# A change to a kernel

A Trainium2 kernel in raw Bass. Each change is traced through the code before it is run; then its result is given, and at the end why.

## The inputs

From the reference program:

~~~python
D_MODEL = 2048
BATCH = 1
SEQ = 256
DEPTH = 1
PLE_DIM = 256
GDN_HEADS = 8
GDN_DK = 128
GDN_DV = 128
GDN_CONV = 4
GDN_CHUNK = 64
MOBA_HEADS = 8
MOBA_DH = 128
MOBA_BLOCK = 256
MOBA_TOPK = 3
MOBA_Q_BLOCK = 64
D_FF = -(-8 * D_MODEL // (3 * 256)) * 256
RMS_EPS = 1e-6
GDN_QK_W = GDN_HEADS * GDN_DK
GDN_V_W = GDN_HEADS * GDN_DV
MOBA_W = MOBA_HEADS * MOBA_DH
MIX_W = GDN_V_W + MOBA_W
IN_SPLITS = (GDN_QK_W, GDN_QK_W, GDN_V_W, GDN_V_W, GDN_HEADS, GDN_HEADS, MOBA_W, MOBA_W, MOBA_W)
IN_W = sum(IN_SPLITS)
CONV_W = 2 * GDN_QK_W + GDN_V_W
kernel_name = "hybrid_gdn_moba_parallel_heads"
_drawn_inputs = setup_inputs
def setup_inputs(seed: int = 0) -> dict:
    key = jax.random.key(seed)
    ks = jax.random.split(key, 20)
    f32 = jnp.float32
    nrm = lambda k, shape, s: jax.random.normal(k, shape, f32) * s
    gain = lambda k, shape: 1.0 + 0.02 * jax.random.normal(k, shape, f32)
    dt = jnp.exp(jax.random.uniform(ks[6], (DEPTH, GDN_HEADS), f32, np.log(1e-3), np.log(1e-1)))
    return {
        "x": jax.random.normal(ks[0], (BATCH, SEQ, D_MODEL), f32),
        "p": jax.random.normal(ks[1], (DEPTH, BATCH, SEQ, PLE_DIM), f32),
        "attn_norm": gain(ks[2], (DEPTH, D_MODEL)),
        "w_in": nrm(ks[3], (DEPTH, D_MODEL, IN_W), D_MODEL ** -0.5),
        "conv_w": nrm(ks[4], (DEPTH, CONV_W, GDN_CONV), GDN_CONV ** -0.5),
        "A_log": jnp.log(jax.random.uniform(ks[5], (DEPTH, GDN_HEADS), f32, 1.0, 16.0)),
        "dt_bias": dt + jnp.log(-jnp.expm1(-dt)),
        "gdn_norm": gain(ks[7], (DEPTH, GDN_DV)),
        "q_norm": gain(ks[8], (DEPTH, MOBA_DH)),
        "k_norm": gain(ks[9], (DEPTH, MOBA_DH)),
        "w_o": nrm(ks[10], (DEPTH, MIX_W, D_MODEL), MIX_W ** -0.5),
        "ffn_norm": gain(ks[11], (DEPTH, D_MODEL)),
        "w_gate": nrm(ks[12], (DEPTH, D_MODEL, D_FF), D_MODEL ** -0.5),
        "w_up": nrm(ks[13], (DEPTH, D_MODEL, D_FF), D_MODEL ** -0.5),
        "w_down": nrm(ks[14], (DEPTH, D_FF, D_MODEL), D_FF ** -0.5),
        "ple_norm": gain(ks[15], (DEPTH, D_MODEL)),
        "w_ple_gate": nrm(ks[16], (DEPTH, D_MODEL, D_MODEL), D_MODEL ** -0.5),
        "w_ple_proj": nrm(ks[17], (DEPTH, PLE_DIM, D_MODEL), PLE_DIM ** -0.5),
    }
def setup_inputs(seed=0):
    import zlib
    import numpy as np
    out = dict(_drawn_inputs(seed))
    spreads = {}
    factors = {'attn_norm': 4.014,
     'gdn_norm': 7.059,
     'q_norm': 8.0,
     'k_norm': 8.0,
     'ffn_norm': 12.793,
     'ple_norm': 200.0,
     'p': 8.0,
     'w_ple_gate': 8.0,
     'w_ple_proj': 8.0}
    for name, (base, spread) in spreads.items():
        noise = np.random.default_rng([zlib.crc32(name.encode()), seed]).standard_normal(out[name].shape)
        drawn = base * np.exp(spread * noise) if base else spread * noise
        out[name] = __import__('jax').numpy.asarray(drawn.astype(out[name].dtype))
    for name, factor in factors.items():
        out[name] = (out[name] * factor).astype(out[name].dtype)
    return out
~~~

## The kernel

This version passes the check below. Parts that the changes do not touch are left out, as marked.

~~~python
from contextlib import ExitStack
import concourse.bass as bass
from concourse import mybir
ALU = mybir.AluOpType
ACT = mybir.ActivationFunctionType
AX_X = mybir.AxisListType.X
F32 = mybir.dt.float32
F32R = mybir.dt.float32r
P = 128
TOK = 256
NT = TOK // P
D = 2048
KT = D // P
CB = 512
FF = 5632
HEADS = 8
HG = 4
PLE = 256
CONV = 4
EPS = 1e-6
BANKS = 4
RING = 4
KU = 2
LEAD = 3
CHAN = 3 * HEADS
C_Z, C_BA, C_MOBA = 3 * HEADS * P, 4 * HEADS * P, 4 * HEADS * P + 2 * HEADS
LEVELS = 7
NEG = -1e30
UPB = KT // KU
U_QKV, B_QKV = 0, 0
U_Z, B_Z = U_QKV + 6 * UPB, 6
U_MIX, B_MIX = U_Z + 2 * UPB, 8
U_WO, B_WO = U_MIX + 6 * UPB, 14
FF_A, FF_B = 6, 5
U_GUA, B_GUA = U_WO + 4 * UPB, 18
U_DA, B_DA = U_GUA + FF_A * 2 * UPB, B_GUA + 2 * FF_A
U_GUB, B_GUB = U_DA + 4 * (FF_A * 4 // KU), B_DA + 4
U_DB, B_DB = U_GUB + FF_B * 2 * UPB, B_GUB + 2 * FF_B
U_PP, B_PP = U_DB + 4 * (FF_B * 4 // KU), B_DB + 4
U_PG, B_PG = U_PP + 4, B_PP + 4
UNITS = U_PG + 4 * UPB
assert not any(u % RING for u in (U_QKV, U_Z, U_MIX, U_WO, U_GUA, U_DA, U_GUB, U_DB, U_PP, U_PG))
QKV_BLOCKS = [(kind, half) for half in range(2) for kind in range(3)]
H2 = P // 2
SPLIT_STEPS = {f"{n}{l}" for n in "YZ" for l in range(1, LEVELS - 1)} | {f"TT{LEVELS - 2}"}
TWO_BANKS = SPLIT_STEPS | {"ct"}
LATER = {"c1": "ct", "c0": "ct", "cs": "ct", "cm": "ct", "o_s": "o", "o_n": "o", "m_sq": "mT", "m_n": "mT", "sx": "sc", "sn": "sc"}
def chunk_steps(b):
    steps = ["q_tok", "k_tok", "gcrow", "v_tok", "rest", "gramQ", "gramA", "rest"]
    for l in range(1, LEVELS - 1):
        steps += [f"Y{l}", f"Z{l}"]
    steps += [f"TT{LEVELS - 2}", f"Y{LEVELS - 1}", "ZT"]
    if b % 2:
        steps += ["ks", "u", "qs", "o", "rest", "o_s", "rest", "o_n", "rest", "ogT"]
    else:
        steps += ["u", "S", "o", "rest", "o_s", "rest", "rest", "o_n", "rest", "ogT"]
    return [(s, b) for s in steps]
# ... lines 58 to 115 left out
                last_read[i] = position[{"ct": ("cs", b), "baT": ("ct", 1)}.get(s, (s, b))]
    banks.update({(s, b): banks[LATER[s], b] for s, b in order if s in LATER})
    return first, at, banks
LAST_PIECES = ((0, 0, CB), (1, 0, CB // 2), (1, CB // 2, CB))
def build(nc, A):
    FIRST, AT, BANK_OF = plan()
    with ExitStack() as ctx:
        place = [16512]
        def sb(name, shape, dtype=F32, at=None):
            size = 4
            for n in shape[1:]:
                size *= n
            where = place[0] if at is None else at
            if at is None:
                place[0] += (size + 31) // 32 * 32
            return nc.alloc_sbuf_tensor_at(name, shape, dtype, offset=where)
        def sem(name):
            return ctx.enter_context(nc.semaphore(name))
        def bank(name):
            return ctx.enter_context(nc.psum_tensor(name, [P, CB], F32))
        xT_hi = sb("xT_hi", [P, KT, TOK], F32R)
        xT_lo = sb("xT_lo", [P, KT, TOK], F32R)
        raw = [sb(f"raw{i}", [P, KU, CB]) for i in range(RING)]
        w_hi = [sb(f"w_hi{i}", [P, KU, CB], F32R) for i in range(RING)]
        w_lo = [sb(f"w_lo{i}", [P, KU, CB], F32R) for i in range(RING)]
        mix = place[0]
        KIB = 1024
# ... lines 143 to 149 left out
        G = [{n: sb(f"{n}{c}", [P, HG, P], at=mix + (40 + 12 * c + 2 * i) * KIB) for i, n in enumerate(names)}
# ... lines 151 to 166 left out
        row_a = sb("row_a", [KT, P], at=mix + 28 * KIB)
# ... lines 168 to 184 left out
        ident = sb("ident", [P, P])
        triu = sb("triu", [P, P])
        ones = sb("ones", [P, P])
# ... lines 188 to 192 left out
        NROW = 3 * KT + 3
        rows = sb("rows", [NROW - KT, P])
        gains = sb("gains", [P, NROW + 2])
        G_ATTN, G_FFN, G_PLE, G_GDN, G_Q, G_K = 0, KT, 2 * KT, 3 * KT, 3 * KT + 1, 3 * KT + 2
        G_QS, G_OG = NROW, NROW + 1
# ... lines 198 to 204 left out
        half = sb("half", [P, 2 * HEADS])
# ... lines 206 to 214 left out
        h_s, h_ms, h_rs = ([sb(f"{n}{i}", [P, NT]) for i in range(2)] for n in ("h_s", "h_ms", "h_rs"))
        pair = [[bank(f"pair{i}{t}") for t in range(2)] for i in range(2)]
        bg = [bank(f"bg{i}") for i in range(BANKS)]
        raw_landed = [sem(f"raw_landed{i}") for i in range(RING)]
        hi_ready, lo_ready, unit_used = sem("hi_ready"), sem("lo_ready"), sem("unit_used")
        pair_free = [sem("pair_free0"), sem("pair_free1")]
        bank_full = [sem(f"bank_full{i}") for i in range(BANKS)]
        bank_free = [sem(f"bank_free{i}") for i in range(BANKS)]
        x_landed, p_landed, attn_landed = [sem(f"x_landed{q}") for q in range(4)], sem("p_landed"), sem("attn_landed")
        small_landed, rows_landed, ba_landed = sem("small_landed"), sem("rows_landed"), sem("ba_landed")
        masks_ready, consts_ready, out_landed = sem("masks_ready"), sem("consts_ready"), sem("out_landed")
        x_sq, x_rstd, ba_scaled = [sem("x_sq0"), sem("x_sq1")], sem("x_rstd"), sem("ba_scaled")
        taps_landed = sem("taps_landed")
        k0_hi, k0_lo = sem("k0_hi"), sem("k0_lo")
        gain_s, x_hi, p_hi, ba_hi, ba_lo = sem("gain_s"), sem("x_hi"), sem("p_hi"), sem("ba_hi"), sem("ba_lo")
        tap3, taps, conv_done = sem("tap3"), sem("taps"), sem("conv_done")
        beta_ready, dt_dve, dt_act, g_ready, egc_ready = (
            sem(n) for n in ("beta_ready", "dt_dve", "dt_act", "g_ready", "egc_ready"))
# ... lines 233 to 247 left out
        def where(step):
            i, use = BANK_OF[step]
            return bg[i], i, use
        def wait_full(eng, step):
            _, i, use = where(step)
            eng.wait_ge(bank_full[i], use + 1)
        def wait_read(eng, step):
            _, i, use = where(step)
            eng.wait_ge(bank_free[i], use + 1)
        def read_out(step, instruction):
            instruction.then_inc(bank_free[where(step)[1]], 1)
        def halves(ap):
            return ap[:, 0:HG * H2].rearrange("p (h n) -> p h n", h=HG)
        def over_heads_half(ap):
            return ap.unsqueeze(1).to_broadcast([P, HG, H2])
        def wait_full_both(eng, step, b):
            wait_full(eng, (step, b))
            wait_full(eng, (step + "+", b))
        def heads(ap):
            return ap.rearrange("p (h n) -> p h n", h=HG)
        def over_cols(ap):
            return ap.unsqueeze(2).to_broadcast([P, HG, P])
        def over_heads(ap):
            return ap.unsqueeze(1).to_broadcast([P, HG, P])
        def wait_block(eng, last_unit):
            eng.wait_ge(unit_used, last_unit + 1)
        def wait_pair_read(eng, block):
            eng.wait_ge(pair_free[block % 2], 2 * (block // 2 + 1))
# ... lines 276 to 282 left out
        x_d = A["x"][0].rearrange("(t p) n -> p t n", p=P)
# ... lines 284 to 286 left out
        def _(sp):
            def load(u, j, w, k, col):
                if not isinstance(u, int) or u >= RING:
                    sp.wait_ge(lo_ready, u - (RING - 1))
                sp.dma_start(raw[j % RING][:], w[:, k:k + KU, bass.ds(col, CB)]).then_inc(raw_landed[j % RING], 16)
            def load_x(q):
                cs = slice(q * CB, (q + 1) * CB)
                sp.dma_start(h[:, :, cs], x_d[:, :, cs]).then_inc(x_landed[q], 16)
            sp.dma_start(row_a[:], A["attn_norm"][0].rearrange("(k p) -> k p", p=P)).then_inc(attn_landed, 16)
            load_x(0)
            for j in range(6 * UPB):
                kind, half = QKV_BLOCKS[j // UPB]
                load(U_QKV + j, j, w_in, KU * (j % UPB), kind * HEADS * P + half * CB)
                if j in (1, 2, 3):
                    load_x(j)
                if j == 3:
                    sp.dma_start(tap_rows[:], A["conv_w"][0].rearrange("(m p) j -> m (p j)", p=P)).then_inc(taps_landed, 16)
                    sp.dma_start(rows[0:KT, :], A["ffn_norm"][0].rearrange("(k p) -> k p", p=P)).then_inc(rows_landed, 16)
                    sp.dma_start(rows[KT:2 * KT, :], A["ple_norm"][0].rearrange("(k p) -> k p", p=P)).then_inc(rows_landed, 16)
                    for i, n in enumerate(("gdn_norm", "q_norm", "k_norm")):
                        sp.dma_start(rows[2 * KT + i:2 * KT + i + 1, :], A[n]).then_inc(rows_landed, 16)
                if j == 4:
                    sp.dma_start(wba_raw[:], w_in[:, :, C_BA:C_MOBA]).then_inc(ba_landed, 16)
                if j == 6:
                    sp.dma_start(a_log[:], A["A_log"].to_broadcast([P, HEADS])).then_inc(small_landed, 16)
                    sp.dma_start(dt_b[:], A["dt_bias"].to_broadcast([P, HEADS])).then_inc(small_landed, 16)
                if j == 8:
                    sp.dma_start(p_in[:], A["p"][0, 0].rearrange("(t p) n -> p t n", p=P)).then_inc(p_landed, 16)
            for j in range(2 * UPB):
                load(U_Z + j, j, w_in, KU * (j % UPB), C_Z + j // UPB * CB)
            with sp.Fori(0, 3) as i:
                for j in range(2 * UPB):
                    load(i * (2 * UPB) + (U_MIX + j), j, w_in, KU * (j % UPB), i * (2 * CB) + (C_MOBA + j // UPB * CB))
            for b in range(4):
                for j in range(UPB):
                    load(U_WO + b * UPB + j, j, w_o, KU * j, b * CB)
            for u0, u1, n, at in ((U_GUA, U_DA, FF_A, 0), (U_GUB, U_DB, FF_B, FF_A)):
                with sp.Fori(0, n) as i:
                    for j in range(2 * UPB):
                        w = w_gate if j < UPB else w_up
                        load(i * (2 * UPB) + (u0 + j), j, w, KU * (j % UPB), i * CB + at * CB)
                per = n * 4 // KU
                with sp.Fori(0, 2) as i:
                    for j in range(2 * per):
                        load(i * (2 * per) + (u1 + j), j, w_down, at * 4 + KU * (j % per),
                             i * (2 * CB) + j // per * CB)
            for b in range(4):
                load(U_PP + b, b, w_pp, 0, b * CB)
            with sp.Fori(0, 2) as i:
                for j in range(2 * UPB):
                    load(i * (2 * UPB) + (U_PG + j), j, w_pg, KU * (j % UPB), i * (2 * CB) + j // UPB * CB)
            for b in range(3):
                sp.wait_ge(out_ready, NT * (b + 1))
                sp.dma_start(out_d[:, :, b * CB:(b + 1) * CB], h[:, :, b * CB:(b + 1) * CB]).then_inc(out_landed, 16)
            for n, (t, lo, up) in enumerate(LAST_PIECES):
                sp.wait_ge(out_ready, NT * 3 + n + 1)
                sp.dma_start(out_d[:, t, 3 * CB + lo:3 * CB + up], h[:, t, 3 * CB + lo:3 * CB + up]).then_inc(out_landed, 16)
            sp.wait_ge(out_landed, 16 * (3 + len(LAST_PIECES)))
        @block.gpsimd
        def _(pool):
            g = nc.gpsimd
            n = 0
            def mask(ins):
                nonlocal n
                n += 1
                ins.then_inc(masks_ready, 1)
                pool.wait_ge(masks_ready, n)
            mask(g.memset(half[:], -0.5))
            mask(g.memset(root[:], 0.5))
            mask(g.memset(ones[:], 1.0))
            mask(g.memset(ident[:], 0.0))
            g.affine_select(out=ident[:], in_=ident[:], compare_op=ALU.not_equal, fill=1.0, base=0,
                            pattern=[[-1, P]], channel_multiplier=1).then_inc(consts_ready, 1)
            def rstd(out, mid, ss, scale, eps, done, count):
                g.tensor_scalar(mid, ss, scale, eps, ALU.mult, ALU.add).then_inc(done, 1)
                pool.wait_ge(done, 2 * count + 1)
                g.tensor_tensor(out, mid, half[:, 0:mid.shape[1]], ALU.pow).then_inc(done, 1)
            mask(g.affine_select(out=triu[:], in_=ones[:], compare_op=ALU.is_ge, fill=0.0, base=0,
                                 pattern=[[1, P]], channel_multiplier=-1))
# ... lines 366 to 389 left out
            def post(step, b):
                c, hg = b % 2, b // 2
                B = G[c]
                hs = slice(HG * hg, HG * hg + HG)
                if step == "k_tok":
                    pool.wait_ge(k_mean, b + 1)
                    g.tensor_tensor(k_len[c][:], k_ms[c][:], root[:, 0:HG], ALU.pow).then_inc(len_ready, 1)
                    pool.wait_ge(fac_ready, 2 * (b + 1))
                    pool.wait_ge(q_sum, b + 1)
                    g.tensor_tensor(B["T"][:], over_heads(triu[:]), over_cols(k_fac[c][:]),
                                    ALU.mult).then_inc(ftri_ready, 1)
                elif step == "gcrow":
                    pool.wait_ge(exp_ready, b + 1)
                    pool.wait_ge(ftri_ready, b + 1)
                    g.tensor_tensor(B["Y"][:], B["Y"][:], B["T"][:], ALU.mult).then_inc(decay_ready, 1)
                    if not c:
                        wait_read(pool, ("k_tok", b))
                        pool.wait_ge(decay_ready, b + 1)
                        g.tensor_tensor(B["KD"][:], B["KD"][:], B["Y"][:, :, P - 1:P].to_broadcast([P, HG, P]),
                                        ALU.mult).then_inc(kd_ready, 1)
                elif step == "m_sq":
                    pool.wait_ge(m_mean, b + 1)
                    g.tensor_tensor(m_rs[c][:], m_ms[c][:], half[:, 0:HG], ALU.pow).then_inc(m_rstd, 1)
                elif step == "o_s":
                    pool.wait_ge(o_sum, 2 * (b + 1))
                    g.tensor_tensor(o_rs[c][:], o_ms[c][:], half[:, 0:HG], ALU.pow).then_inc(o_rstd, 1)
# ... lines 416 to 431 left out
        def _(pe):
            mm, tp = nc.tensor.matmul, nc.tensor.transpose
            def use(u):
                pe.wait_ge(lo_ready, u + 1)
            def k_tile(j, kk, hi, lo, banks, first, last):
                wh, wl = w_hi[j % RING][:, kk, :], w_lo[j % RING][:, kk, :]
                for t in range(NT):
                    ts = slice(t * P, t * P + P)
                    mm(banks[t][:], hi[:, ts], wh, start=first, stop=False)
                    mm(banks[t][:], hi[:, ts], wl, start=False, stop=False)
                    m = mm(banks[t][:], lo[:, ts], wh, start=False, stop=last)
                return m
            def k_tile_ba(k, bk):
                o = bk[0:2 * HEADS, 0:TOK]
                mm(o, wba_hi[:, k, :], xT_hi[:, k, :], start=(k == 0), stop=False)
                mm(o, wba_lo[:, k, :], xT_hi[:, k, :], start=False, stop=False)
                return mm(o, wba_hi[:, k, :], xT_lo[:, k, :], start=False, stop=(k == KT - 1))
            def burst(s):
# ... lines 450 to 477 left out
                if step == "gains":
                    pe.wait_ge(rows_landed if b else attn_landed, 16 * 5 if b else 16)
                    if b:
                        last = tp(bk[:, 0:NROW - KT], rows[:], ident[0:NROW - KT, 0:NROW - KT])
                    else:
                        pe.wait_ge(consts_ready, 1)
                        last = tp(bk[:, 0:KT], row_a[:], ident[0:KT, 0:KT])
                elif step in ("x", "hA", "hB"):
                    if step == "x":
                        pe.wait_ge(x_landed[b // 2], 16)
                    elif b % 2 == 0:
                        block = (B_WO if step == "hA" else B_DB) + b // 2
                        wait_pair_read(pe, block)
                    for kk in range(2):
                        for t in range(NT):
                            k = 2 * b + kk
                            last = tp(bk[:, kk * TOK + t * P:kk * TOK + t * P + P], h[:, t, k * P:(k + 1) * P], ident[:])
                elif step == "p":
                    pe.wait_ge(p_landed, 16)
                    for kk in range(2):
                        for t in range(NT):
# ... lines 499 to 554 left out
            def delta(step, b, bh, B, c, hg):
# ... lines 556 to 616 left out
                return last
            def warm_up(count):
                for _ in range(count):
                    mm(pair[1][1][:, 0:P], ones[:], ones[:], start=True, stop=True)
            pe.wait_ge(masks_ready, 3)
            warm_up(5)
            burst(("gains", 0))
            warm_up(3)
            burst(("x", 0))
            burst(("x", 1))
            warm_up(6)
            for n in range(6):
                if n >= 2:
                    wait_pair_read(pe, B_QKV + n - 2)
# ... lines 631 to 633 left out
                    pe.wait_ge(bank_free[i], use_n)
                for j in range(UPB):
                    u = U_QKV + n * UPB + j
                    if u:
                        use(u)
                    for kk in range(KU):
                        k = KU * j + kk
                        if n == 0 and kk == 0:
                            wait_read(pe, ("x", j))
                        if u == 0:
                            pe.wait_ge(lo_ready if kk else k0_lo, 1)
                        last = k_tile(j, kk, xT_hi[:, k, :], xT_lo[:, k, :], pair[n % 2], k == 0, k == KT - 1)
                        if kk == KU - 1:
                            last.then_inc(unit_used, 1)
# ... lines 648 to 672 left out
            def mixed(b, k):
                if b == 0 and k in (0, HG):
                    for c in range(2):
                        wait_read(pe, ("ogT", k // HG * 2 + c))
                if b == 0 and k >= HEADS:
                    wait_read(pe, ("pv", k - HEADS))
                if k < HEADS:
                    return og_hi[:, k, :], og_lo[:, k, :]
                return om_hi[:, k - HEADS, :], om_lo[:, k - HEADS, :]
            straight(U_WO, B_WO, 4, UPB, mixed)
            def turn_act():
                for q in range(2):
                    for kk in range(2):
                        for t in range(NT):
                            cs = slice((2 * q + kk) * P, (2 * q + kk + 1) * P)
                            m = tp(bg[q][:, kk * TOK + t * P:kk * TOK + t * P + P], act_s[t][:, cs], ident[:])
                    m.then_inc(ff_full[q], 1)
# ... lines 690 to 713 left out
                def turn_last():
                    pe.wait_ge(pair_free[1], bd)
                    turn_act()
                def activations(b, k):
                    if b == 0 and k in (0, 4 * (n - 1)):
                        for q in range(2):
                            pe.wait_ge(ff_free[q], n0 + (n if k else n - 1))
                    return actT_hi[:, k, :], actT_lo[:, k, :]
                straight(ud, bd, 4, n * 4 // KU, activations, turn_last)
            def normed(b, k):
                if b == 0 and k in (0, 12):
                    for g in (range(6) if k == 0 else (6, 7)):
                        wait_read(pe, ("hB", g))
                return xT_hi[:, k, :], xT_lo[:, k, :]
# ... lines 728 to 750 left out
        @block.scalar
        def _(act):
            f = nc.scalar.activation
            act.wait_ge(masks_ready, 1)
            f(warm[:], half[:, 0:1], ACT.Square)
            def split(u, j):
                act.wait_ge(raw_landed[j % RING], (u - j % RING) * (16 // RING) + 16)
                if not isinstance(u, int) or u >= RING:
                    act.wait_ge(unit_used, u - (RING - 1))
                f(w_hi[j % RING][:], raw[j % RING][:], ACT.Copy).then_inc(hi_ready, 1)
            def post(step, b):
                bk, i, use_n = where((step, b))
                bh = heads(bk[:])
                c, hg = b % 2, b // 2
                ts = slice(c * P, c * P + P)
                B = G[c]
# ... lines 767 to 772 left out
                elif step == "gains":
                    wait_full(act, s)
                    f(gains[:, KT:NROW], bk[:, 0:NROW - KT], ACT.Copy).then_inc(gain_s, 1)
                    f(gains[:, G_OG:G_OG + 1], bk[:, G_GDN - KT:G_GDN - KT + 1], ACT.Copy,
                      scale=float(P) ** 0.5).then_inc(gain_s, 1)
# ... lines 778 to 780 left out
                elif step in ("x", "hA", "hB"):
                    col = {"x": G_ATTN, "hA": G_FFN, "hB": G_PLE}[step]
                    wait_full(act, s)
                    for kk in range(2):
                        k = 2 * b + kk
                        f(xT_hi[:, k, :], bk[:, kk * TOK:(kk + 1) * TOK], ACT.Copy,
                          scale=gains[:, col + k:col + k + 1]).then_inc(x_hi, 1)
                elif step == "p":
                    wait_full(act, s)
                    f(pT_hi[:].rearrange("p k n -> p (k n)"), bk[:], ACT.Copy).then_inc(p_hi, 1)
                elif step == "taps":
                    wait_full(act, s)
# ... lines 793 to 807 left out
                    wait_full(act, s)
                    f(sc["egc"][:], bk[:, 0:2 * HEADS].rearrange("p (t n) -> p t n", t=NT), ACT.Exp).then_inc(egc_ready, 1)
                elif step == "ct":
                    kind, half = QKV_BLOCKS[b]
                    if b:
                        act.wait_ge(conv_done, 2 * b)
                    else:
                        wait_read(act, ("taps", 0))
                    for m in range(4):
                        t0 = kind * HEADS + 4 * half + m
                        key = ("ct+" if m > 1 else "ct", b)
                        if m % 2 == 0:
                            wait_full(act, key)
                        cs = slice(m % 2 * TOK, (m % 2 + 1) * TOK)
                        f(mn[m // 2][:, cs], where(key)[0][:, cs], ACT.Copy,
                          scale=convw[:, t0 * CONV + CONV - 1:t0 * CONV + CONV]).then_inc(tap3, 1)
                elif step == "cs":
                    for q in range(2):
# ... lines 826 to 886 left out
                elif step == "pv":
                    wait_full(act, s)
                    f(om_hi[:, b, :], bk[:, 0:TOK], ACT.Copy).then_inc(om_hi_ready, 1)
            def pp_end(b):
                wait_block(act, U_PP + b)
                for t in range(NT):
                    f(pp[:, t, b * CB:(b + 1) * CB], pair[(B_PP + b) % 2][t][:], ACT.Copy).then_inc(pair_free[(B_PP + b) % 2], 1)
            def x_square(q):
                act.wait_ge(x_landed[2 * q], 16)
                act.wait_ge(x_landed[2 * q + 1], 16)
                cs = slice(q * (D // 2), (q + 1) * (D // 2))
                f(x_junk[:, cs], h[:, 0, cs], ACT.Square, scale=float(D) ** -0.5,
                  accum_out=x_half[0][:, q:q + 1]).then_inc(x_sq[0], 1)
            post("gains", 0)
            post("x", 0)
            post("x", 1)
            act.wait_ge(raw_landed[0], 16)
            f(w_hi[0][:, 0, :], raw[0][:, 0, :], ACT.Copy).then_inc(k0_hi, 1)
            f(w_hi[0][:, 1, :], raw[0][:, 1, :], ACT.Copy).then_inc(hi_ready, 1)
            split(1, 1)
            def qkv_end(n):
                wait_block(act, U_QKV + n * UPB + UPB - 1)
                if n == 0:
                    act.wait_ge(x_rstd, 4)
                for t in range(NT):
                    f(tq[t][:], pair[n % 2][t][:], ACT.Copy, scale=x_rs[:, t:t + 1]).then_inc(pair_free[n % 2], 1)
            def z_end(b):
                wait_block(act, U_Z + (b + 1) * UPB - 1)
                if b:
                    wait_pair_read(act, B_Z + b - 1)
                else:
                    act.wait_ge(conv_done, 12)
                for t in range(NT):
                    f(sq[t][:], pair[(B_Z + b) % 2][t][:], ACT.Sigmoid, scale=x_rs[:, t:t + 1]).then_inc(z_sig, 1)
            for n in range(6):
                for j in range(UPB):
# ... lines 923 to 927 left out
                    for k in range(2):
                        for s in AT[u][k]:
                            post(*s)
                    if n == 0 and j == UPB - 1:
                        act.wait_ge(ba_landed, 16)
                        f(wba_hi[:], wba_raw[:], ACT.Copy).then_inc(ba_hi, 1)
                    if n == 2 and j in (1, 5):
                        post("ba" if j == 1 else "gc", 0)
# ... lines 936 to 938 left out
            def mix_end(b):
                wait_block(act, U_MIX + b * UPB + UPB - 1)
                n = B_MIX + b
                for t in range(NT):
                    f(mv[:, t, (b - 4) * CB:(b - 3) * CB], pair[n % 2][t][:], ACT.Copy,
                      scale=x_rs[:, t:t + 1]).then_inc(pair_free[n % 2], 1)
            def res_end(last_unit, i, n):
                wait_block(act, last_unit)
                bno = (B_WO if i == 0 else B_DB) + n
                wait_pair_read(act, bno)
                for t in range(NT):
                    f(junk[:], h[:, t, n * CB:(n + 1) * CB], ACT.Square, accum_out=h_ss[i][:, t, n:n + 1]).then_inc(h_sq, 1)
                    act.wait_ge(h_sq, 8 * i + 2 * n + t + 1)
# ... lines 952 to 962 left out
            def turned(n, kt):
                for q in range(2):
                    act.wait_ge(ff_full[q], n + 1)
                    act.wait_ge(h_rstd, 2)
                    f(actT_hi[:, bass.ds(kt + 2 * q, 2), :], bg[q][:].rearrange("p (k n) -> p k n", k=2),
                      ACT.Copy).then_inc(act_hi_ready, 1)
# ... lines 969 to 1028 left out
        def _(dve):
            v = nc.vector
            def split(u, j):
                dve.wait_ge(hi_ready, u + 1)
                v.tensor_tensor(w_lo[j % RING][:], raw[j % RING][:], w_hi[j % RING][:].bitcast(F32),
                                ALU.subtract).then_inc(lo_ready, 1)
            hi_base = {"x": 0, "hA": KT, "hB": 2 * KT}
            def flip(out, tile):
                return v.transpose(out[:].rearrange("p h n -> p (h n)"), tile[:].rearrange("p h n -> p (h n)"))
            def post(step, b):
                bk, i, use_n = where((step, b))
                bh = heads(bk[:])
                c, hg = b % 2, b // 2
                ts = slice(c * P, c * P + P)
                B = G[c]
                hs = slice(HG * hg, HG * hg + HG)
                s = (step, b)
                if step in ("x", "hA", "hB"):
                    col = {"x": G_ATTN, "hA": G_FFN, "hB": G_PLE}[step]
                    dve.wait_ge(x_hi, hi_base[step] + 2 * b + 2)
                    for kk in range(2):
                        k = 2 * b + kk
                        m = v.scalar_tensor_tensor(out=xT_lo[:, k, :], in0=bk[:, kk * TOK:(kk + 1) * TOK],
                                                   scalar=gains[:, col + k:col + k + 1],
                                                   in1=xT_hi[:, k, :].bitcast(F32), op0=ALU.mult, op1=ALU.subtract)
                    read_out(s, m)
                elif step == "p":
                    dve.wait_ge(p_hi, 1)
                    read_out(s, v.tensor_tensor(pT_lo[:].rearrange("p k n -> p (k n)"), bk[:],
# ... lines 1058 to 1082 left out
                    read_out(s, v.tensor_copy(sc["gc"][:], bk[:, 0:2 * HEADS].rearrange("p (t n) -> p t n", t=NT)))
                elif step in ("ct", "c1", "c0"):
                    tap = {"ct": 2, "c1": 1, "c0": 0}[step]
                    kind, half = QKV_BLOCKS[b]
                    sh = CONV - 1 - tap
                    for m in range(4):
                        t0 = kind * HEADS + 4 * half + m
                        if tap == 2:
                            dve.wait_ge(tap3, b * 4 + (m // 2 * 2 + 2))
                        else:
# ... lines 1093 to 1095 left out
                        v.scalar_tensor_tensor(out=o, in0=src, scalar=convw[:, t0 * CONV + tap:t0 * CONV + tap + 1], in1=o,
                                               op0=ALU.mult, op1=ALU.add).then_inc(taps, 1)
                elif step == "cm":
                    kind, half = QKV_BLOCKS[b]
                    for q in range(2):
                        wait_read(dve, ("ct+" if q else "ct", b))
                        t0 = kind * HEADS + 4 * half + 2 * q
                        v.tensor_tensor(ch[:, t0:t0 + 2, :], mn[q][:].rearrange("p (m n) -> p m n", m=2),
                                        sq[q][:].rearrange("p (m n) -> p m n", m=2), ALU.mult).then_inc(conv_done, 1)
                elif step == "q_tok":
# ... lines 1106 to 1225 left out
                elif step == "sn":
# ... lines 1227 to 1230 left out
                    v.tensor_scalar(o[:, 0:P], o[:, 0:P], inv[:, 0:1], None, ALU.mult)
                    v.tensor_scalar(o[:, P:3 * P], o[:, P:3 * P], inv[:, 1:2], None, ALU.mult).then_inc(p_ready, 1)
                elif step == "pv":
                    dve.wait_ge(om_hi_ready, b + 1)
                    read_out(s, v.tensor_tensor(om_lo[:, b, :], bk[:, 0:TOK], om_hi[:, b, :].bitcast(F32), ALU.subtract))
            post("x", 0)
            post("x", 1)
            def x_square(q):
                dve.wait_ge(x_landed[2 * q], 16)
                dve.wait_ge(x_landed[2 * q + 1], 16)
                cs = slice(q * (D // 2), (q + 1) * (D // 2))
                v.tensor_tensor_reduce(x_junk2[:, cs], h[:, 1, cs], h[:, 1, cs], 1.0 / D, 0.0, ALU.mult, ALU.add,
                                       x_half[1][:, q:q + 1]).then_inc(x_sq[1], 1)
            dve.wait_ge(k0_hi, 1)
            v.tensor_tensor(w_lo[0][:, 0, :], raw[0][:, 0, :], w_hi[0][:, 0, :].bitcast(F32), ALU.subtract).then_inc(k0_lo, 1)
            dve.wait_ge(hi_ready, 1)
            v.tensor_tensor(w_lo[0][:, 1, :], raw[0][:, 1, :], w_hi[0][:, 1, :].bitcast(F32), ALU.subtract).then_inc(lo_ready, 1)
            split(1, 1)
            def z_end(b):
                for t in range(NT):
                    dve.wait_ge(z_sig, 2 * b + t + 1)
                    v.scalar_tensor_tensor(out=zg[:, t, b * CB:(b + 1) * CB], in0=pair[(B_Z + b) % 2][t][:],
                                           scalar=x_rs[:, t:t + 1], in1=sq[t][:], op0=ALU.mult,
                                           op1=ALU.mult).then_inc(pair_free[(B_Z + b) % 2], 1)
            for n in range(6):
                for j in range(UPB):
# ... lines 1257 to 1261 left out
                    for k in range(2):
                        for s in AT[u][k]:
                            post(*s)
                    if n == 0 and j == UPB - 1:
                        dve.wait_ge(ba_hi, 1)
                        v.tensor_tensor(wba_lo[:], wba_raw[:], wba_hi[:].bitcast(F32), ALU.subtract).then_inc(ba_lo, 1)
                    if n == 2 and j in (1, 5):
                        post("ba" if j == 1 else "gc", 0)
            def res_end(last_unit, i, n):
                wait_block(dve, last_unit)
                bno = (B_WO if i == 0 else B_DB) + n
                for t in range(NT):
                    o = h[:, t, n * CB:(n + 1) * CB]
                    v.tensor_tensor(o, o, pair[bno % 2][t][:], ALU.add).then_inc(pair_free[bno % 2], 1)
                if n == 3:
                    dve.wait_ge(h_sq, 8 * (i + 1))
                    v.reduce_sum(h_s[i][:], h_ss[i][:], AX_X).then_inc(h_sum, 1)
# ... lines 1279 to 1287 left out
            def turned(n, kt):
                for q in range(2):
                    dve.wait_ge(act_hi_ready, n * 2 + (q + 1))
                    ks = bass.ds(kt + 2 * q, 2)
                    v.tensor_tensor(actT_lo[:, ks, :], bg[q][:].rearrange("p (k n) -> p k n", k=2),
                                    actT_hi[:, ks, :].bitcast(F32), ALU.subtract).then_inc(ff_free[q], 1)
# ... lines 1294 to 1356 left out
_INS = ["x", "p", "attn_norm", "w_in", "conv_w", "A_log", "dt_bias", "gdn_norm", "q_norm", "k_norm",
        "w_o", "ffn_norm", "w_gate", "w_up", "w_down", "ple_norm", "w_ple_gate", "w_ple_proj"]
def kernel(**inputs):
# ... lines 1360 to 1365 left out
    for name in _INS:
        a = _np.ascontiguousarray(inputs[name])
        arrays[f"in_{name}_dram"] = a
        args[name] = nc.dram_tensor(f"in_{name}_dram", a.shape, _mybir.dt.from_np(a.dtype), kind="ExternalInput").ap()
    args["out"] = nc.dram_tensor("out_0_dram", (1, TOK, D), _mybir.dt.float32, kind="ExternalOutput").ap()
# ... lines 1371 to 1374 left out
~~~

## The check

Each version is built for the chip and then run in the instruction-level simulator with its race detector on. The run must end, and the outputs must be finite and agree with the reference within bounds. A version can fail by a data race, a semaphore race, a deadlock, NaN or inf, wrong values, a read of memory that it has not written, or a refusal by the build. The simulator fills memory that was never written with NaN and refuses most reads of bytes that still belong to an earlier tile.

## Change 1, to the kernel above

~~~diff
--- before.py
+++ after.py
@@ -116,6 +116,8 @@
                 last_read[i] = position[{"ct": ("cs", b), "baT": ("ct", 1)}.get(s, (s, b))]
     banks.update({(s, b): banks[LATER[s], b] for s, b in order if s in LATER})
     return first, at, banks
+X_PIECES = ((0, CB // 2), (CB // 2, CB), (CB, 2 * CB), (2 * CB, 3 * CB), (3 * CB, D))
+X_PIECE_OF = (0, 1, 2, 2, 3, 3, 4, 4)
 LAST_PIECES = ((0, 0, CB), (1, 0, CB // 2), (1, CB // 2, CB))
 def build(nc, A):
     FIRST, AT, BANK_OF = plan()
@@ -215,17 +217,19 @@
         h_s, h_ms, h_rs = ([sb(f"{n}{i}", [P, NT]) for i in range(2)] for n in ("h_s", "h_ms", "h_rs"))
         pair = [[bank(f"pair{i}{t}") for t in range(2)] for i in range(2)]
         bg = [bank(f"bg{i}") for i in range(BANKS)]
+        x1_bank = pair[1][0]
         raw_landed = [sem(f"raw_landed{i}") for i in range(RING)]
         hi_ready, lo_ready, unit_used = sem("hi_ready"), sem("lo_ready"), sem("unit_used")
         pair_free = [sem("pair_free0"), sem("pair_free1")]
         bank_full = [sem(f"bank_full{i}") for i in range(BANKS)]
         bank_free = [sem(f"bank_free{i}") for i in range(BANKS)]
-        x_landed, p_landed, attn_landed = [sem(f"x_landed{q}") for q in range(4)], sem("p_landed"), sem("attn_landed")
+        x_landed, p_landed, attn_landed = [sem(f"x_landed{n}") for n in range(len(X_PIECES))], sem("p_landed"), sem("attn_landed")
         small_landed, rows_landed, ba_landed = sem("small_landed"), sem("rows_landed"), sem("ba_landed")
         masks_ready, consts_ready, out_landed = sem("masks_ready"), sem("consts_ready"), sem("out_landed")
         x_sq, x_rstd, ba_scaled = [sem("x_sq0"), sem("x_sq1")], sem("x_rstd"), sem("ba_scaled")
         taps_landed = sem("taps_landed")
         k0_hi, k0_lo = sem("k0_hi"), sem("k0_lo")
+        x1_full, x1_lo = sem("x1_full"), sem("x1_lo")
         gain_s, x_hi, p_hi, ba_hi, ba_lo = sem("gain_s"), sem("x_hi"), sem("p_hi"), sem("ba_hi"), sem("ba_lo")
         tap3, taps, conv_done = sem("tap3"), sem("taps"), sem("conv_done")
         beta_ready, dt_dve, dt_act, g_ready, egc_ready = (
@@ -289,16 +293,15 @@
                 if not isinstance(u, int) or u >= RING:
                     sp.wait_ge(lo_ready, u - (RING - 1))
                 sp.dma_start(raw[j % RING][:], w[:, k:k + KU, bass.ds(col, CB)]).then_inc(raw_landed[j % RING], 16)
-            def load_x(q):
-                cs = slice(q * CB, (q + 1) * CB)
-                sp.dma_start(h[:, :, cs], x_d[:, :, cs]).then_inc(x_landed[q], 16)
-            sp.dma_start(row_a[:], A["attn_norm"][0].rearrange("(k p) -> k p", p=P)).then_inc(attn_landed, 16)
+            def load_x(n):
+                cs = slice(*X_PIECES[n])
+                sp.dma_start(h[:, :, cs], x_d[:, :, cs]).then_inc(x_landed[n], 16)
             load_x(0)
             for j in range(6 * UPB):
                 kind, half = QKV_BLOCKS[j // UPB]
                 load(U_QKV + j, j, w_in, KU * (j % UPB), kind * HEADS * P + half * CB)
-                if j in (1, 2, 3):
-                    load_x(j)
+                if j < 4:
+                    load_x(j + 1)
                 if j == 3:
                     sp.dma_start(tap_rows[:], A["conv_w"][0].rearrange("(m p) j -> m (p j)", p=P)).then_inc(taps_landed, 16)
                     sp.dma_start(rows[0:KT, :], A["ffn_norm"][0].rearrange("(k p) -> k p", p=P)).then_inc(rows_landed, 16)
@@ -351,9 +354,9 @@
                 n += 1
                 ins.then_inc(masks_ready, 1)
                 pool.wait_ge(masks_ready, n)
+            mask(g.memset(ones[:], 1.0))
             mask(g.memset(half[:], -0.5))
             mask(g.memset(root[:], 0.5))
-            mask(g.memset(ones[:], 1.0))
             mask(g.memset(ident[:], 0.0))
             g.affine_select(out=ident[:], in_=ident[:], compare_op=ALU.not_equal, fill=1.0, base=0,
                             pattern=[[-1, P]], channel_multiplier=1).then_inc(consts_ready, 1)
@@ -484,14 +487,19 @@
                         last = tp(bk[:, 0:KT], row_a[:], ident[0:KT, 0:KT])
                 elif step in ("x", "hA", "hB"):
                     if step == "x":
-                        pe.wait_ge(x_landed[b // 2], 16)
+                        pe.wait_ge(x_landed[X_PIECE_OF[b]], 16)
                     elif b % 2 == 0:
                         block = (B_WO if step == "hA" else B_DB) + b // 2
                         wait_pair_read(pe, block)
                     for kk in range(2):
                         for t in range(NT):
                             k = 2 * b + kk
-                            last = tp(bk[:, kk * TOK + t * P:kk * TOK + t * P + P], h[:, t, k * P:(k + 1) * P], ident[:])
+                            o = x1_bank if (s, kk) == (("x", 0), 1) else bk
+                            m = tp(o[:, kk * TOK + t * P:kk * TOK + t * P + P], h[:, t, k * P:(k + 1) * P], ident[:])
+                            if (s, kk, t) == (("x", 0), 1, NT - 1):
+                                m.then_inc(x1_full, 1)
+                            else:
+                                last = m
                 elif step == "p":
                     pe.wait_ge(p_landed, 16)
                     for kk in range(2):
@@ -618,13 +626,13 @@
             def warm_up(count):
                 for _ in range(count):
                     mm(pair[1][1][:, 0:P], ones[:], ones[:], start=True, stop=True)
-            pe.wait_ge(masks_ready, 3)
+            pe.wait_ge(masks_ready, 1)
             warm_up(5)
             burst(("gains", 0))
             warm_up(3)
             burst(("x", 0))
+            warm_up(3)
             burst(("x", 1))
-            warm_up(6)
             for n in range(6):
                 if n >= 2:
                     wait_pair_read(pe, B_QKV + n - 2)
@@ -634,14 +642,16 @@
                     pe.wait_ge(bank_free[i], use_n)
                 for j in range(UPB):
                     u = U_QKV + n * UPB + j
-                    if u:
+                    if u > 1:
                         use(u)
                     for kk in range(KU):
                         k = KU * j + kk
                         if n == 0 and kk == 0:
                             wait_read(pe, ("x", j))
-                        if u == 0:
-                            pe.wait_ge(lo_ready if kk else k0_lo, 1)
+                        elif u == 0:
+                            pe.wait_ge(x1_lo, 1)
+                        if u < 2:
+                            pe.wait_ge(lo_ready if kk else k0_lo, u + 1)
                         last = k_tile(j, kk, xT_hi[:, k, :], xT_lo[:, k, :], pair[n % 2], k == 0, k == KT - 1)
                         if kk == KU - 1:
                             last.then_inc(unit_used, 1)
@@ -751,14 +761,15 @@
         @block.scalar
         def _(act):
             f = nc.scalar.activation
-            act.wait_ge(masks_ready, 1)
+            act.dma_start(row_a[:], A["attn_norm"][0].rearrange("(k p) -> k p", p=P)).then_inc(attn_landed, 16)
+            act.wait_ge(masks_ready, 2)
             f(warm[:], half[:, 0:1], ACT.Square)
             def split(u, j):
                 act.wait_ge(raw_landed[j % RING], (u - j % RING) * (16 // RING) + 16)
                 if not isinstance(u, int) or u >= RING:
                     act.wait_ge(unit_used, u - (RING - 1))
                 f(w_hi[j % RING][:], raw[j % RING][:], ACT.Copy).then_inc(hi_ready, 1)
-            def post(step, b):
+            def post(step, b, half=None):
                 bk, i, use_n = where((step, b))
                 bh = heads(bk[:])
                 c, hg = b % 2, b // 2
@@ -781,9 +792,11 @@
                 elif step in ("x", "hA", "hB"):
                     col = {"x": G_ATTN, "hA": G_FFN, "hB": G_PLE}[step]
                     wait_full(act, s)
-                    for kk in range(2):
+                    if s == ("x", 0):
+                        act.wait_ge(x1_full, half)
+                    for kk in (0, 1) if half is None else (half,):
                         k = 2 * b + kk
-                        f(xT_hi[:, k, :], bk[:, kk * TOK:(kk + 1) * TOK], ACT.Copy,
+                        f(xT_hi[:, k, :], (x1_bank if half else bk)[:, kk * TOK:(kk + 1) * TOK], ACT.Copy,
                           scale=gains[:, col + k:col + k + 1]).then_inc(x_hi, 1)
                 elif step == "p":
                     wait_full(act, s)
@@ -808,13 +821,13 @@
                     wait_full(act, s)
                     f(sc["egc"][:], bk[:, 0:2 * HEADS].rearrange("p (t n) -> p t n", t=NT), ACT.Exp).then_inc(egc_ready, 1)
                 elif step == "ct":
-                    kind, half = QKV_BLOCKS[b]
+                    kind, part = QKV_BLOCKS[b]
                     if b:
                         act.wait_ge(conv_done, 2 * b)
                     else:
                         wait_read(act, ("taps", 0))
                     for m in range(4):
-                        t0 = kind * HEADS + 4 * half + m
+                        t0 = kind * HEADS + 4 * part + m
                         key = ("ct+" if m > 1 else "ct", b)
                         if m % 2 == 0:
                             wait_full(act, key)
@@ -892,18 +905,22 @@
                 for t in range(NT):
                     f(pp[:, t, b * CB:(b + 1) * CB], pair[(B_PP + b) % 2][t][:], ACT.Copy).then_inc(pair_free[(B_PP + b) % 2], 1)
             def x_square(q):
-                act.wait_ge(x_landed[2 * q], 16)
-                act.wait_ge(x_landed[2 * q + 1], 16)
+                for n in ((3, 4) if q else (0, 1, 2)):
+                    act.wait_ge(x_landed[n], 16)
                 cs = slice(q * (D // 2), (q + 1) * (D // 2))
                 f(x_junk[:, cs], h[:, 0, cs], ACT.Square, scale=float(D) ** -0.5,
                   accum_out=x_half[0][:, q:q + 1]).then_inc(x_sq[0], 1)
+            def split_k(u, k):
+                if not k:
+                    act.wait_ge(raw_landed[u], 16)
+                f(w_hi[u][:, k, :], raw[u][:, k, :], ACT.Copy).then_inc(hi_ready if k else k0_hi, 1)
             post("gains", 0)
-            post("x", 0)
+            for k in range(KU):
+                post("x", 0, k)
+                split_k(0, k)
             post("x", 1)
-            act.wait_ge(raw_landed[0], 16)
-            f(w_hi[0][:, 0, :], raw[0][:, 0, :], ACT.Copy).then_inc(k0_hi, 1)
-            f(w_hi[0][:, 1, :], raw[0][:, 1, :], ACT.Copy).then_inc(hi_ready, 1)
-            split(1, 1)
+            for k in range(KU):
+                split_k(1, k)
             def qkv_end(n):
                 wait_block(act, U_QKV + n * UPB + UPB - 1)
                 if n == 0:
@@ -928,7 +945,7 @@
                     for k in range(2):
                         for s in AT[u][k]:
                             post(*s)
-                    if n == 0 and j == UPB - 1:
+                    if n == 0 and j == 5:
                         act.wait_ge(ba_landed, 16)
                         f(wba_hi[:], wba_raw[:], ACT.Copy).then_inc(ba_hi, 1)
                     if n == 2 and j in (1, 5):
@@ -1035,7 +1052,7 @@
             hi_base = {"x": 0, "hA": KT, "hB": 2 * KT}
             def flip(out, tile):
                 return v.transpose(out[:].rearrange("p h n -> p (h n)"), tile[:].rearrange("p h n -> p (h n)"))
-            def post(step, b):
+            def post(step, b, half=None):
                 bk, i, use_n = where((step, b))
                 bh = heads(bk[:])
                 c, hg = b % 2, b // 2
@@ -1045,13 +1062,16 @@
                 s = (step, b)
                 if step in ("x", "hA", "hB"):
                     col = {"x": G_ATTN, "hA": G_FFN, "hB": G_PLE}[step]
-                    dve.wait_ge(x_hi, hi_base[step] + 2 * b + 2)
-                    for kk in range(2):
+                    dve.wait_ge(x_hi, hi_base[step] + 2 * b + (1 if half == 0 else 2))
+                    for kk in (0, 1) if half is None else (half,):
                         k = 2 * b + kk
-                        m = v.scalar_tensor_tensor(out=xT_lo[:, k, :], in0=bk[:, kk * TOK:(kk + 1) * TOK],
+                        m = v.scalar_tensor_tensor(out=xT_lo[:, k, :], in0=(x1_bank if half else bk)[:, kk * TOK:(kk + 1) * TOK],
                                                    scalar=gains[:, col + k:col + k + 1],
                                                    in1=xT_hi[:, k, :].bitcast(F32), op0=ALU.mult, op1=ALU.subtract)
-                    read_out(s, m)
+                    if half:
+                        m.then_inc(x1_lo, 1)
+                    else:
+                        read_out(s, m)
                 elif step == "p":
                     dve.wait_ge(p_hi, 1)
                     read_out(s, v.tensor_tensor(pT_lo[:].rearrange("p k n -> p (k n)"), bk[:],
@@ -1083,10 +1103,10 @@
                     read_out(s, v.tensor_copy(sc["gc"][:], bk[:, 0:2 * HEADS].rearrange("p (t n) -> p t n", t=NT)))
                 elif step in ("ct", "c1", "c0"):
                     tap = {"ct": 2, "c1": 1, "c0": 0}[step]
-                    kind, half = QKV_BLOCKS[b]
+                    kind, part = QKV_BLOCKS[b]
                     sh = CONV - 1 - tap
                     for m in range(4):
-                        t0 = kind * HEADS + 4 * half + m
+                        t0 = kind * HEADS + 4 * part + m
                         if tap == 2:
                             dve.wait_ge(tap3, b * 4 + (m // 2 * 2 + 2))
                         else:
@@ -1096,10 +1116,10 @@
                         v.scalar_tensor_tensor(out=o, in0=src, scalar=convw[:, t0 * CONV + tap:t0 * CONV + tap + 1], in1=o,
                                                op0=ALU.mult, op1=ALU.add).then_inc(taps, 1)
                 elif step == "cm":
-                    kind, half = QKV_BLOCKS[b]
+                    kind, part = QKV_BLOCKS[b]
                     for q in range(2):
                         wait_read(dve, ("ct+" if q else "ct", b))
-                        t0 = kind * HEADS + 4 * half + 2 * q
+                        t0 = kind * HEADS + 4 * part + 2 * q
                         v.tensor_tensor(ch[:, t0:t0 + 2, :], mn[q][:].rearrange("p (m n) -> p m n", m=2),
                                         sq[q][:].rearrange("p (m n) -> p m n", m=2), ALU.mult).then_inc(conv_done, 1)
                 elif step == "q_tok":
@@ -1233,19 +1253,22 @@
                 elif step == "pv":
                     dve.wait_ge(om_hi_ready, b + 1)
                     read_out(s, v.tensor_tensor(om_lo[:, b, :], bk[:, 0:TOK], om_hi[:, b, :].bitcast(F32), ALU.subtract))
-            post("x", 0)
-            post("x", 1)
             def x_square(q):
-                dve.wait_ge(x_landed[2 * q], 16)
-                dve.wait_ge(x_landed[2 * q + 1], 16)
+                for n in ((3, 4) if q else (0, 1, 2)):
+                    dve.wait_ge(x_landed[n], 16)
                 cs = slice(q * (D // 2), (q + 1) * (D // 2))
                 v.tensor_tensor_reduce(x_junk2[:, cs], h[:, 1, cs], h[:, 1, cs], 1.0 / D, 0.0, ALU.mult, ALU.add,
                                        x_half[1][:, q:q + 1]).then_inc(x_sq[1], 1)
-            dve.wait_ge(k0_hi, 1)
-            v.tensor_tensor(w_lo[0][:, 0, :], raw[0][:, 0, :], w_hi[0][:, 0, :].bitcast(F32), ALU.subtract).then_inc(k0_lo, 1)
-            dve.wait_ge(hi_ready, 1)
-            v.tensor_tensor(w_lo[0][:, 1, :], raw[0][:, 1, :], w_hi[0][:, 1, :].bitcast(F32), ALU.subtract).then_inc(lo_ready, 1)
-            split(1, 1)
+            def split_k(u, k):
+                dve.wait_ge(hi_ready if k else k0_hi, u + 1)
+                v.tensor_tensor(w_lo[u][:, k, :], raw[u][:, k, :], w_hi[u][:, k, :].bitcast(F32),
+                                ALU.subtract).then_inc(lo_ready if k else k0_lo, 1)
+            for k in range(KU):
+                post("x", 0, k)
+                split_k(0, k)
+            post("x", 1)
+            for k in range(KU):
+                split_k(1, k)
             def z_end(b):
                 for t in range(NT):
                     dve.wait_ge(z_sig, 2 * b + t + 1)
@@ -1262,7 +1285,7 @@
                     for k in range(2):
                         for s in AT[u][k]:
                             post(*s)
-                    if n == 0 and j == UPB - 1:
+                    if n == 0 and j == 5:
                         dve.wait_ge(ba_hi, 1)
                         v.tensor_tensor(wba_lo[:], wba_raw[:], wba_hi[:].bitcast(F32), ALU.subtract).then_inc(ba_lo, 1)
                     if n == 2 and j in (1, 5):
~~~

### Trace

**Step 1. The diff, hunk by hunk.**
- `X_PIECES` has five column ranges; `X_PIECE_OF` maps step b to a piece.
- `x1_bank = pair[1][0]`; `x_landed` grows to five semaphores; `x1_full` and `x1_lo` are new.
- SP: `load_x(n)` loads a piece, with pieces 1 to 4 after units 0 to 3. The `row_a` load leaves SP.
- Pool: the memset of `ones` moves before `half` and `root`.
- PE burst: x waits by piece. For ("x", 0), kk = 1 goes to `x1_bank`, and its last transpose increments `x1_full`.
- PE start: `masks_ready` 1 instead of 3; warm-ups rearranged; units 0 and 1 use `k0_lo`, `lo_ready` and `x1_lo`.
- ACT: loads `row_a`, waits for `masks_ready` 2, and `post` takes `half`. `ct` renames its local to `part`; `split_k` is new; `x_square` waits by piece; `ba` moves to j = 5.
- DVE: the same shape, with `x1_lo` and `read_out` split by half.

**Step 2. Do the pieces cover what is read?** They are 0:256, 256:512, 512:1024, 1024:1536 and 1536:2048. Step b reads columns 256b to 256b+255: b=0 piece 0, b=1 piece 1, b=2,3 piece 2, b=4,5 piece 3, b=6,7 piece 4. `x_square(0)` reads 0:1024 and waits for 0, 1, 2; `x_square(1)` waits for 3 and 4. SP issues piece 4 after unit 3, before the first `lo_ready` wait at u = 4, so no reader waits on a load that is held back. Each semaphore has one DMA and is awaited at 16.

**Step 3. `row_a` from ACT.** ACT is an HWDGE issuer, and the destination is SBUF. PE still waits for `attn_landed` 16 before `tp(bk[:, 0:KT], row_a[:], ...)`. Later reuse of those bytes was ordered behind that transpose, not behind SP's issue, as far as the printed lines show. The queue change removes no printed order.

**Step 4. The masks.** Pool waits after each memset, so count 1 is `ones`, 2 is `half`, 3 is `root`, 4 is `ident`. PE's warm-up reads only `ones` at 1. ACT's `warm` reads `half` at 2. PE reads `ident` after `consts_ready` 1. Any wait of 3 or more elsewhere covers the same set as before. Hidden waits below 3 cannot be seen.

**Step 5. Burst ("x", 0), run by hand.** (kk,t) = (0,0) and (0,1) go to bk columns 0:128 and 128:256. (1,0) goes to `x1_bank` 256:384 and becomes `last`. (1,1) goes to 384:512 and takes `x1_full`. So the full count of bk rides on (1,0), which is in the other bank. Does it still prove bk written? The Trainium skill's TensorE page says matmuls start and complete in program order, so (0,0) and (0,1) are complete. The end of `burst` is left out; it presumably increments through `last`. No instruction receives both increments.

**Step 6. ACT halves.** Half 0 waits for the bank's full count and `wait_ge(x1_full, 0)`, which holds at once. It reads bk 0:256 into xT_hi tile 0, and x_hi = 1. Half 1 waits for `x1_full` 1, reads `x1_bank` 256:512 and gives x_hi = 2. `(x1_bank if half else bk)` picks bk for both None and 0. The printed pre-loop calls for ("x", 0) always pass a half; the same step was already processed before the loop in the old code, so a repeat from `AT` would have broken that too.

**Step 7. DVE halves and bank conflicts.** Half 0 waits for x_hi 1, reads bk and does `read_out`. ACT's only read of bk is then complete, so freeing it is right. Half 1 waits for x_hi 2, reads `x1_bank` and increments `x1_lo`. While DVE reads bk, ACT may read `x1_bank`, a different bank. PE's last write there precedes `x1_full`. `warm_up` writes `pair[1][1]`, another bank; burst ("x", 1) writes its own background bank.

**Step 8. When is `pair[1][0]` reused?** Block n = 0 accumulates in `pair[0]`. Block n = 1 has no pair wait (`n >= 2`). Could its matmul overwrite a transpose that is still being read? PE passed `pe.wait_ge(x1_lo, 1)` at u = 0, kk = 1, and DVE's half 1 had already waited for ACT's half 1, so both reads are behind it. Its first matmul uses start=True, which clears the stale bits; both banks of the pair are started.

**Step 9. PE waits for units 0 and 1.**
- u=0, kk=0: read of ("x", 0), then k0_lo 1. Tile 0 of xT and w is ready.
- u=0, kk=1: the `elif` gives x1_lo 1, then lo_ready 1. Tile 1 is ready.
- u=1, kk=0: read of ("x", 1), then k0_lo 2.
- u=1, kk=1: lo_ready 2; tile 3 came with the whole ("x", 1).
- u=2: `use(2)` waits for lo_ready 3, as before. For n = 5 the `elif` never fires, since u is not 0.

**Step 10. Split counts and ring.** ACT's `split_k(0,0)` gives k0_hi 1, (0,1) hi_ready 1, (1,0) k0_hi 2, (1,1) hi_ready 2. DVE waits for those same numbers and reaches lo_ready 2 after unit 1. SP's load of unit 4 needs lo_ready 1, posted by the k=1 subtract of raw[0]. The k=0 subtract came earlier on the strictly FIFO DVE and itself followed ACT's k=0 copy. Unit 5 needs 2, for raw[1], likewise. The hidden loop's first split should be unit 2, as before.

**Step 11. Is there a cycle?** PE's bursts wait for DMA, `consts_ready` and fresh banks. ACT runs x0 half 0, w0 k0, x0 half 1, w0 k1, x1, w1 k0, w1 k1. DVE follows in the same order, one signal behind. ACT's waits here need PE bursts, DMA and Pool's masks, and PE issues the bursts they need, `gains`, ("x", 0) and ("x", 1), before its first wait on DVE. No cycle.

**Step 12. The name `half`.** Before, `kind, half = ...` made `half` local in both `post` functions, so no other branch there could read the tensor. The assignments in `ct`, `c1`, `c0` and `cm` are renamed with their printed uses. Lines 1093 to 1095 are left out and unchanged; a use of the tuple's `half` there would now be None. They set `src` and `o` from m and sh, most likely. Pool and `warm` keep the outer tensor.

**Step 13. `ba` at j = 5.** SP issues `wba_raw` after unit 4, which needs only lo_ready 1. ACT then waits for 16 at j = 5, which is met. DVE waits for `ba_hi` at the same place. The wait and the call of PE's consumer `k_tile_ba`, and whether `wba_hi` or `wba_lo` share bytes with a buffer alive between j = 5 and 7, lie in lines left out. `wba_raw` was already written from j = 4.

**Step 14. Weighing.** No printed line yields a fault. The riskiest new access is the borrowing of `pair[1][0]` for tile 1, closed by `pe.wait_ge(x1_lo, 1)` before block 1. The residue is the unseen placement of the `wba` buffers and the hidden tap lines. The forecast is a pass.

Verdict before the run: it passes the check (chance of passing: 87 in 100).

### Result

The version passed the check.

## Why change 1 passed

A near version failed with a data race:

~~~text
PsumBankConflict: PSUM bank conflict (core 0): DVE READ(bg1) and the earlier Activation READ(bg1) both use PSUM bank 5, partitions 0-31, and nothing orders them: the earlier instruction is Activation instruction #6 and engine DVE is only synchronized with Activation instructions through #4.
Prior Instruction I-7272 : ACT Activation wait:S[bank_full1]>=1 out=[dt.float32r@xT_hi_49_set+256:[[4096, 128], [1, 256]]] in=[dt.float32@bg1_set+256:[[512, 128], [1, 256]], 0, dt.float32@gains_130_set+1:[[53, 128], [1, 1]], 0] func=ActivationFunctionType.Copy  update:S[x_hi]++1
[cut]
~~~

From that version to this one:

~~~diff
--- before.py
+++ after.py
@@ -218,4 +218,5 @@
         pair = [[bank(f"pair{i}{t}") for t in range(2)] for i in range(2)]
         bg = [bank(f"bg{i}") for i in range(BANKS)]
+        x1_bank = pair[1][0]
         raw_landed = [sem(f"raw_landed{i}") for i in range(RING)]
         hi_ready, lo_ready, unit_used = sem("hi_ready"), sem("lo_ready"), sem("unit_used")
@@ -229,5 +230,5 @@
         taps_landed = sem("taps_landed")
         k0_hi, k0_lo = sem("k0_hi"), sem("k0_lo")
-        x_lo0 = sem("x_lo0")
+        x1_full, x1_lo = sem("x1_full"), sem("x1_lo")
         gain_s, x_hi, p_hi, ba_hi, ba_lo = sem("gain_s"), sem("x_hi"), sem("p_hi"), sem("ba_hi"), sem("ba_lo")
         tap3, taps, conv_done = sem("tap3"), sem("taps"), sem("conv_done")
@@ -494,5 +495,10 @@
                         for t in range(NT):
                             k = 2 * b + kk
-                            last = tp(bk[:, kk * TOK + t * P:kk * TOK + t * P + P], h[:, t, k * P:(k + 1) * P], ident[:])
+                            o = x1_bank if (s, kk) == (("x", 0), 1) else bk
+                            m = tp(o[:, kk * TOK + t * P:kk * TOK + t * P + P], h[:, t, k * P:(k + 1) * P], ident[:])
+                            if (s, kk, t) == (("x", 0), 1, NT - 1):
+                                m.then_inc(x1_full, 1)
+                            else:
+                                last = m
                 elif step == "p":
                     pe.wait_ge(p_landed, 16)
@@ -641,8 +647,8 @@
                     for kk in range(KU):
                         k = KU * j + kk
-                        if k == 0:
-                            pe.wait_ge(x_lo0, 1)
-                        elif n == 0 and kk == (not j):
+                        if n == 0 and kk == 0:
                             wait_read(pe, ("x", j))
+                        elif u == 0:
+                            pe.wait_ge(x1_lo, 1)
                         if u < 2:
                             pe.wait_ge(lo_ready if kk else k0_lo, u + 1)
@@ -787,7 +793,9 @@
                     col = {"x": G_ATTN, "hA": G_FFN, "hB": G_PLE}[step]
                     wait_full(act, s)
+                    if s == ("x", 0):
+                        act.wait_ge(x1_full, half)
                     for kk in (0, 1) if half is None else (half,):
                         k = 2 * b + kk
-                        f(xT_hi[:, k, :], bk[:, kk * TOK:(kk + 1) * TOK], ACT.Copy,
+                        f(xT_hi[:, k, :], (x1_bank if half else bk)[:, kk * TOK:(kk + 1) * TOK], ACT.Copy,
                           scale=gains[:, col + k:col + k + 1]).then_inc(x_hi, 1)
                 elif step == "p":
@@ -1055,12 +1063,12 @@
                 if step in ("x", "hA", "hB"):
                     col = {"x": G_ATTN, "hA": G_FFN, "hB": G_PLE}[step]
+                    dve.wait_ge(x_hi, hi_base[step] + 2 * b + (1 if half == 0 else 2))
                     for kk in (0, 1) if half is None else (half,):
                         k = 2 * b + kk
-                        dve.wait_ge(x_hi, hi_base[step] + k + 1)
-                        m = v.scalar_tensor_tensor(out=xT_lo[:, k, :], in0=bk[:, kk * TOK:(kk + 1) * TOK],
+                        m = v.scalar_tensor_tensor(out=xT_lo[:, k, :], in0=(x1_bank if half else bk)[:, kk * TOK:(kk + 1) * TOK],
                                                    scalar=gains[:, col + k:col + k + 1],
                                                    in1=xT_hi[:, k, :].bitcast(F32), op0=ALU.mult, op1=ALU.subtract)
-                    if half == 0:
-                        m.then_inc(x_lo0, 1)
+                    if half:
+                        m.then_inc(x1_lo, 1)
                     else:
                         read_out(s, m)
~~~

The easiest place to break was the early start of DVE on tile 0, while ACT still had tile 1 to copy. In the near version both halves of ("x", 0) lay in one bank. ACT's half 1 waited only for `bank_full1` (the message shows `wait:S[bank_full1]>=1`). DVE waited for `x_hi` at `hi_base[step] + k + 1`, which is 1 for half 0. The blamed ACT instruction writes `xT_hi` from offset 256 and reads `bg1` from offset 256 with gain column 1, so it is tile 1. The DVE reader is cut off, but it is the half 0 `scalar_tensor_tensor`: half 1 waits for `x_hi` 2, which the blamed ACT instruction itself posts. The columns differ, yet the bank is the same.

The message states the rule, and the Trainium skill's PSUM page agrees: two engines on one bank and quadrant collide, two reads included.

In the passing version `o = x1_bank if (s, kk) == (("x", 0), 1) else bk` moves tile 1 to `pair[1][0]`, and both readers choose it with `(x1_bank if half else bk)`. After `x_hi` 1 ACT no longer reads `bk` for this step. Half 1 and every whole step wait for `hi_base[step] + 2 * b + 2`, so ACT has finished both reads. `pe.wait_ge(x1_lo, 1)` keeps block 1 out of the borrowed bank.

On a chip. No chip run of this version is shown, and a pass in the simulator leaves that open.

The trace in hindsight. Step 7 decided it: it pairs DVE's read of `bk` with ACT's read of `x1_bank`, "a different bank". That is the separation the near version lacked. Step 8 closes the reuse of the borrowed bank. 

Step 14 ranks the borrowing of `pair[1][0]` as riskiest, while the near run shows the shared bank of step 7 as the risk that fired. Step 5 on the increment after `burst`, step 7 on the bank of ("x", 1), step 12 on the tap lines and step 13 on the `wba` buffers rested on left-out lines. The pass settles these for the simulator.

To carry over. When a PSUM tile's evacuation is cut in halves so that a second engine starts after the first half, check by bank and not by columns whether the first engine still has to read the same bank; two reads also collide.
